# A change to a kernel

A Trainium2 kernel in Tile. Each change is traced through the code before it is run; then its result is given, and at the end why.

## The inputs

From the reference program:

~~~python
D_MODEL = 1024
BATCH = 1
SEQ = 1024
DEPTH = 1
CHUNK = 64
EPS = 1e-6
D_MIX = D_MODEL
D_A = D_MIX // 2
A_HEADS = 4
A_HEAD_DIM = D_A // A_HEADS
GMLP_BLOCK = 128
D_B = D_MIX - D_A
B_HEADS = 4
B_KEY_DIM = D_B // B_HEADS
B_VAL_DIM = D_B // B_HEADS
D_BK = B_HEADS * B_KEY_DIM
D_BV = B_HEADS * B_VAL_DIM
D_IN = 2 * D_A + 2 * D_BK + 2 * D_BV
N_GROUPS = 4
EXPERTS_PER_GROUP = 8
N_EXPERTS = N_GROUPS * EXPERTS_PER_GROUP
TOP_K_IN_GROUP = 2
D_EXPERT = D_MODEL // 2
MOE_BLOCK = 256
kernel_name = "hybrid_gmlp_hgrn2_hiermoe_block"
_drawn_inputs = setup_inputs
def setup_inputs(seed: int = 0) -> dict:
    key = jax.random.key(seed)
    ks = jax.random.split(key, 20)
    nrm = jax.random.normal
    f32 = jnp.float32
    d = D_MODEL
    return {
        "x": nrm(ks[0], (BATCH, SEQ, d), f32),
        "norm1_gain": 1.0 + 0.05 * nrm(ks[1], (DEPTH, d), f32),
        "w_in": nrm(ks[2], (DEPTH, d, D_IN), f32) * d ** -0.5,
        "gmlp_v_gain": 1.0 + 0.05 * nrm(ks[3], (DEPTH, D_A), f32),
        "gmlp_w_s": nrm(ks[4], (DEPTH, A_HEADS, GMLP_BLOCK, GMLP_BLOCK), f32) * 0.5 * GMLP_BLOCK ** -0.5,
        "gmlp_b_s": 1.0 + 0.1 * nrm(ks[5], (DEPTH, A_HEADS, GMLP_BLOCK), f32),
        "hgrn_lower_bounds": 0.1 * nrm(ks[6], (DEPTH + 1, D_BK), f32),
        "hgrn_out_gain": 1.0 + 0.05 * nrm(ks[7], (DEPTH, D_BV), f32),
        "w_out": nrm(ks[8], (DEPTH, D_MIX, d), f32) * D_MIX ** -0.5,
        "norm2_gain": 1.0 + 0.05 * nrm(ks[9], (DEPTH, d), f32),
        "w_group_router": nrm(ks[10], (DEPTH, d, N_GROUPS), f32) * d ** -0.5,
        "b_group_router": 0.01 * nrm(ks[11], (DEPTH, N_GROUPS), f32),
        "w_expert_router": nrm(ks[12], (DEPTH, d, N_EXPERTS), f32) * d ** -0.5,
        "b_expert_router": 0.01 * nrm(ks[13], (DEPTH, N_EXPERTS), f32),
        "w_gate": nrm(ks[14], (DEPTH, N_EXPERTS, d, D_EXPERT), f32) * d ** -0.5,
        "w_up": nrm(ks[15], (DEPTH, N_EXPERTS, d, D_EXPERT), f32) * d ** -0.5,
        "w_down": nrm(ks[16], (DEPTH, N_EXPERTS, D_EXPERT, d), f32) * D_EXPERT ** -0.5,
        "final_gain": 1.0 + 0.05 * nrm(ks[17], (d,), f32),
    }
def setup_inputs(seed=0):
    import zlib
    import numpy as np
    out = dict(_drawn_inputs(seed))
    spreads = {}
    factors = {'gmlp_v_gain': 3.264,
     'hgrn_lower_bounds': 4.891,
     'b_group_router': 8.0,
     'b_expert_router': 3.679}
    for name, (base, spread) in spreads.items():
        noise = np.random.default_rng([zlib.crc32(name.encode()), seed]).standard_normal(out[name].shape)
        drawn = base * np.exp(spread * noise) if base else spread * noise
        out[name] = __import__('jax').numpy.asarray(drawn.astype(out[name].dtype))
    for name, factor in factors.items():
        out[name] = (out[name] * factor).astype(out[name].dtype)
    return out
~~~

## The kernel

This version passes the check below. Parts that the changes do not touch are left out, as marked.

~~~python
from contextlib import ExitStack
import concourse.bass as bass
import concourse.tile as tile
from concourse import mybir
from concourse.bass import ds
from concourse._compat import with_exitstack
F32 = mybir.dt.float32
F32R = mybir.dt.float32r
BF16 = mybir.dt.bfloat16
I32 = mybir.dt.int32
AF = mybir.ActivationFunctionType
OP = mybir.AluOpType
AX = mybir.AxisListType
PSUM = bass.MemoryType.PSUM
DRAM = bass.MemoryType.DRAM
P = 128
S = 1024
D = 1024
KT = D // P
NT = S // P
DIN = 3072
CH = 64
H = 4
NE = 32
# ... lines 25 to 34 stand in the diff
@with_exitstack
def body(ctx, tc, x, norm1_gain, w_in, v_gain, w_s, b_s, lower, out_gain, w_out, norm2_gain,
         w_gr, b_gr, w_er, b_er, w_gate, w_up, w_down, final_gain, out):
    nc = tc.nc
    V, A, T, G = nc.vector, nc.scalar, nc.tensor, nc.gpsimd
    x2, out2 = x[0], out[0]
    w_in2, w_out2 = w_in[0], w_out[0]
    wg3, wu3, wd3 = w_gate[0], w_up[0], w_down[0]
    def bc(src, n):
        return bass.AP(tensor=src.tensor, offset=src.offset, ap=[[0, P], [1, n]])
# ... lines 45 to 51 stand in the diff
    ident = const([P, P], F32, "ident")
    V.memset(ident, 1.0)
    G.affine_select(ident, ident, pattern=[[1, P]], compare_op=OP.is_equal, fill=0.0, base=0, channel_multiplier=-1)
    upto = const([P, P], I32, "upto")
    V.memset(upto, 1)
    G.affine_select(upto, upto, pattern=[[1, P]], compare_op=OP.is_ge, fill=0, base=0, channel_multiplier=-1)
    before_f = const([P, P], F32, "before_f")
    V.memset(before_f, 1.0)
    G.affine_select(before_f, before_f, pattern=[[1, P]], compare_op=OP.is_gt, fill=0.0, base=0, channel_multiplier=-1)
    before = const([P, P], BF16, "before")
    V.tensor_copy(before, before_f)
    ones = const([P, P], BF16, "ones")
    V.memset(ones, 1.0)
    ones_f = const([P, 1], F32, "ones_f")
    V.memset(ones_f, 1.0)
    eps = const([P, 1], F32, "eps")
    V.memset(eps, EPS)
    down8 = const([P, EPG], F32, "down8")
    G.iota(down8, pattern=[[-1, EPG]], base=EPG, channel_multiplier=0, allow_small_or_imprecise_dtypes=True)
    base_row = const([P, NE], F32, "base_row")
    G.iota(base_row, pattern=[[CAP, NE]], base=0, channel_multiplier=0, allow_small_or_imprecise_dtypes=True)
    vg = const([P, 512], F32, "vg")
    nc.scalar.dma_start(vg, bc(v_gain, 512))
    og = const([P, 512], F32, "og")
    nc.scalar.dma_start(og, bc(out_gain, 512))
    bs = const([P, H, P], F32, "bs")
    nc.scalar.dma_start(bs.rearrange("p a b -> p (a b)"), bc(b_s, 512))
    wr = const([P, KT, NG + NE], F32, "wr")
    nc.scalar.dma_start(wr[:, :, 0:NG], w_gr[0].rearrange("(k p) c -> p k c", p=P))
    nc.scalar.dma_start(wr[:, :, NG:], w_er[0].rearrange("(k p) c -> p k c", p=P))
    rb = const([P, NG + NE], F32, "rb")
    nc.scalar.dma_start(rb[:, 0:NG], bc(b_gr, NG))
# ... lines 84 to 90 stand in the diff
    def bank(tag, bufs=1, dt=F32):
        return ps.tile([P, 512], dt, name=tag, tag=tag, bufs=bufs)
    wstack = ExitStack()
    wpool = wstack.enter_context(tc.tile_pool(name="wpool", bufs=9, side="left"))
    mixh = wstack.enter_context(tc.tile_pool(name="mixh", bufs=1, side="left"))
    mhi, mlo = {}, {}
    def mix_tiles(pool, k):
        mhi[k] = pool.tile([P, S], F32R, name=f"mhi{k}")
        mlo[k] = pool.tile([P, S], F32R, name=f"mlo{k}")
    for h in range(H):
        mix_tiles(mixh, 4 + h)
    n1stack = ExitStack()
    n1pool = n1stack.enter_context(tc.tile_pool(name="n1pool", bufs=1, side="right"))
    nh = n1pool.tile([P, KT, S], F32R, name="nh")
    nl = n1pool.tile([P, KT, S], F32R, name="nl")
    hst = ExitStack()
    hp = hst.enter_context(tc.tile_pool(name="hp", bufs=1, side="left"))
    g1 = hp.tile([P, D], F32, name="g1", tag="b")
    nc.scalar.dma_start(g1, bc(norm1_gain, D))
# ... lines 110 to 122 stand in the diff
    def head_src(h):
        def f(k):
            return bass.AP(tensor=w_in2.tensor, offset=w_in2.offset + k * P * DIN + 1024 + h * P,
                           ap=[[DIN, P], [512, 4], [1, P]])
        return f
    def pair_src(p):
        def f(k):
            return bass.AP(tensor=w_in2.tensor, offset=w_in2.offset + k * P * DIN + p * 256,
                           ap=[[DIN, P], [512, 2], [1, 256]])
        return f
    def rstd(ss, n, pool, name, w):
        r = pool.tile([P, w], F32, name=name)
        A.activation(r, ss, AF.Sqrt, bias=eps, scale=1.0 / n)
        V.reciprocal(r, r)
        return r
    chunk = load_chunk(head_src(0))
    for t in range(NT):
        xt = hp.tile([P, D], F32, name="xt", tag=("qe", "ke")[t % 2])
        nc.sync.dma_start(xt, rows(x2, t * P, P))
        sq = hp.tile([P, D], F32, name="n1", tag=("ki", "q")[t % 2])
        ss = hp.tile([P, 1], F32, name="ss", bufs=2)
        A.activation(sq, xt, AF.Square, accum_out=ss)
        r = rstd(ss, D, hp, "rs", 1)
        V.scalar_tensor_tensor(sq, xt, r, g1, op0=OP.mult, op1=OP.mult)
        for half in range(2):
            pt = bank("tp", 2).rearrange("p (a b) -> p a b", a=4)
            for k in range(4):
                T.transpose(pt[:, k, :], sq[:, (4 * half + k) * P:(4 * half + k + 1) * P], ident)
            hi = nh[:, 4 * half:4 * half + 4, t * P:(t + 1) * P]
            split(hi, nl[:, 4 * half:4 * half + 4, t * P:(t + 1) * P], pt)
    def mm3(acc, k, n, lh, ll, rh, rl):
        T.matmul(acc, lh, rh, start=k == 0, stop=False)
        T.matmul(acc, lh, rl, start=False, stop=False)
        T.matmul(acc, ll, rh, start=False, stop=k == n - 1)
    def proj_t(chunk, c0, half):
        acc = bank("acc", 3)
        for k in range(KT):
            hi, lo = chunk[k]
            ts = slice(512 * half, 512 * half + 512)
            mm3(acc, k, KT, hi[:, c0:c0 + P], lo[:, c0:c0 + P], nh[:, k, ts], nl[:, k, ts])
        return acc
    def proj_n(chunk, t):
        acc = bank("acc", 3)[:, :256]
        for k in range(KT):
            hi, lo = chunk[k]
# ... lines 168 to 179 stand in the diff
        V.tensor_tensor(lt[:, i], lt[:, i], lm, op=OP.subtract)
    A.activation(lt, lt, AF.Exp)
    V.tensor_tensor(lm, lt[:, 0], lt[:, 1], op=OP.add)
    V.reciprocal(lm, lm)
    lb = hp.tile([P, H], F32, name="lb")
    V.tensor_tensor(lb, lt[:, 0], lm, op=OP.mult)
    lb1 = hp.tile([P, H], F32, name="lb1")
    V.tensor_scalar(lb1, lb, -1.0, 1.0, op0=OP.mult, op1=OP.add)
    wst = const([P, H, P], F32, "wst")
    ws_n = hp.tile([P, H, P], F32, name="ws_n", tag="sq", bufs=2)
    nc.scalar.dma_start(ws_n, w_s[0].rearrange("g i j -> i g j"))
    wsp = bank("tp", 2).rearrange("p (a b) -> p a b", a=H)
    for g in range(H):
        T.transpose(wsp[:, g, :], ws_n[:, g, :], ident)
# ... lines 194 to 197 left out
    for i in range(2):
        s_t = hp.tile([P, 4, P], F32, name=f"sc{i}")
        V.memset(s_t, 0.0)
        sc.append(s_t)
    def head(h, chunk, nxt, natural_first):
        nat = hp.tile([P, NT, 2, P], F32, name="nat")
        def naturals():
            for t in range(NT):
                acc = proj_n(chunk, t)
                A.copy(nat[:, t], acc)
        if natural_first:
            naturals()
        kk = hp.tile([P, S], F32, name="kk")
        q = hp.tile([P, S], F32, name="q")
        for half in range(2):
            acc = proj_t(chunk, P, half)
            A.activation(kk[:, 512 * half:512 * half + 512], acc, AF.Sigmoid)
        for half in range(2):
            acc = proj_t(chunk, 0, half)
            qs = q[:, 512 * half:512 * half + 512]
            A.activation(qs, acc, AF.Sigmoid)
            V.tensor_tensor(qs, acc, qs, op=OP.mult)
# ... lines 220 to 222 left out
        b = hp.tile([P, S], F32, name="b")
        V.tensor_scalar(kk, kk, lb1[:, h:h + 1], lb[:, h:h + 1], op0=OP.mult, op1=OP.add)
        A.activation(b, kk, AF.Ln)
        V.tensor_scalar(kk, kk, -1.0, 1.0, op0=OP.mult, op1=OP.add)
        b8 = b.rearrange("p (c j) -> p c j", j=8)
        for j in range(1, 8):
            V.tensor_tensor(b8[:, :, j], b8[:, :, j], b8[:, :, j - 1], op=OP.add)
        tot = hp.tile([P, S // 8], F32, name="tot")
        V.tensor_copy(tot, b8[:, :, 7])
        t8 = tot.rearrange("p (c j) -> p c j", j=8)
        for j in range(1, 8):
            V.tensor_tensor(t8[:, :, j], t8[:, :, j], t8[:, :, j - 1], op=OP.add)
        b64 = b.rearrange("p (c j i) -> p c j i", j=8, i=8)
        V.tensor_tensor(b64[:, :, 1:], b64[:, :, 1:], t8[:, :, 0:7, None].to_broadcast([P, S // CH, 7, 8]), op=OP.add)
        bc64 = b.rearrange("p (c i) -> p c i", i=CH)
        b2 = b.rearrange("p (t c i) -> p t c i", c=2, i=CH)
        k2 = kk.rearrange("p (t c i) -> p t c i", c=2, i=CH)
        q2 = q.rearrange("p (t c i) -> p t c i", c=2, i=CH)
        ke = hp.tile([P, S], F32, name="ke")
        V.tensor_tensor(ke.rearrange("p (c i) -> p c i", i=CH), bc64,
                        bc64[:, :, CH // 2 - 1:CH // 2].to_broadcast([P, S // CH, CH]), op=OP.subtract)
        qe = hp.tile([P, S], F32, name="qe")
        A.activation(qe, ke, AF.Exp)
        V.tensor_tensor(qe, q, qe, op=OP.mult)
        A.activation(ke, ke, AF.Exp, scale=-1.0)
        V.tensor_tensor(ke, kk, ke, op=OP.mult)
        qo = hp.tile([P, NT, CH], F32, name="qo")
        A.activation(qo, b2[:, :, 1], AF.Exp)
        V.tensor_tensor(qo, qo, q2[:, :, 1], op=OP.mult)
        ko = hp.tile([P, NT, CH], F32, name="ko")
        V.tensor_tensor(ko, b2[:, :, 0, CH - 1:CH].to_broadcast([P, NT, CH]), b2[:, :, 0], op=OP.subtract)
        A.activation(ko, ko, AF.Exp)
        V.tensor_tensor(ko, ko, k2[:, :, 0], op=OP.mult)
# ... lines 256 to 261 left out
        V.tensor_tensor(ki, kk, ki, op=OP.mult)
# ... lines 263 to 265 left out
        V.tensor_tensor(b, q, b, op=OP.mult)
# ... lines 267 to 271 left out
        for half in range(2):
            kn = hp.tile([P, 4, P], F32, name="kn", bufs=2)
            pt = bank("tp", 2).rearrange("p (a b) -> p a b", a=4)
# ... lines 275 to 285 left out
            sm = sc[half]
            V.copy_predicated(sm, upto[:, None, :].to_broadcast([P, 4, P]), sp)
            up = bank("up").rearrange("p (a b) -> p a b", a=4)
            op = bank("op").rearrange("p (a b) -> p a b", a=4)
            for i in range(4):
                t = 4 * half + i
                vt = nat[:, t, 0]
                T.matmul(op[:, i], sm[:, i], vt, start=True, stop=state is None)
                if state is not None:
                    T.matmul(op[:, i], bt[:, t], state, start=False, stop=True)
                if t == NT - 1:
                    break
                T.matmul(up[:, i], kn[:, i], vt, start=True, stop=True)
                new = hp.tile([P, P], F32, name="state", bufs=2)
                if state is None:
                    V.tensor_copy(new, up[:, i])
                else:
                    V.scalar_tensor_tensor(new, state, dec[:, t:t + 1], up[:, i], op0=OP.mult, op1=OP.add)
                state = new
            sq = hp.tile([P, 4, P], F32, name="sq", bufs=2)
            A.activation(sq, op, AF.Square)
            ss = hp.tile([P, 4], F32, name="ss4", bufs=2)
            V.tensor_reduce(ss, sq, axis=AX.X, op=OP.add)
            r = rstd(ss, P, hp, "rs4", 4)
            for i in range(4):
                V.scalar_tensor_tensor(sq[:, i], op[:, i], r[:, i:i + 1], gs[:, 4 * half + i], op0=OP.mult, op1=OP.mult)
            pt = bank("tp", 2).rearrange("p (a b) -> p a b", a=4)
            for i in range(4):
                T.transpose(pt[:, i, :], sq[:, i], ident)
            hs = slice(512 * half, 512 * half + 512)
            split(mhi[4 + h][:, hs], mlo[4 + h][:, hs], pt.rearrange("p a b -> p (a b)"))
        return following
    for h in range(H):
        nsrc = head_src(h + 1) if h + 1 < H else pair_src(0)
        chunk = head(h, chunk, lambda: load_chunk(nsrc), h == 0)
    hst.close()
    mixg = wstack.enter_context(tc.tile_pool(name="mixg", bufs=1, side="left"))
    for g in range(H):
        mix_tiles(mixg, g)
    gst = ExitStack()
    gp = gst.enter_context(tc.tile_pool(name="gp", bufs=1, side="left"))
    def wout_src(c):
        def f(k):
            return w_out2[k * P:(k + 1) * P, c * 512:(c + 1) * 512]
        return f
    for p in range(2):
        gv = gp.tile([P, NT, 2, P], F32, name="gv")
        ss = gp.tile([P, NT * 2], F32, name="ssv")
        for t in range(NT):
            acc = proj_n(chunk, t)
            A.activation(gv[:, t], acc, AF.Gelu)
            for g in range(2):
                s_ = gp.tile([P, P], F32, name="scr", bufs=2)
                V.scalar_tensor_tensor(s_, gv[:, t, g], 1.0, gv[:, t, g], op0=OP.mult, op1=OP.mult,
                                       accum_out=ss[:, 2 * t + g:2 * t + g + 1])
        r = rstd(ss, P, gp, "rsv", NT * 2)
        for t in range(NT):
            for g in range(2):
                cc = (2 * p + g) * P
                V.scalar_tensor_tensor(gv[:, t, g], gv[:, t, g], r[:, 2 * t + g:2 * t + g + 1], vg[:, cc:cc + P],
                                       op0=OP.mult, op1=OP.mult)
        for half in range(2):
            for g in range(2):
                gg = 2 * p + g
                acc = proj_t(chunk, g * P, half)
                u = gp.tile([P, 512], F32, name="u", bufs=2)
                A.activation(u, acc, AF.Gelu)
                mp = bank("sp").rearrange("p (a b) -> p a b", a=4)
                for i in range(4):
                    T.matmul(mp[:, i], gv[:, 4 * half + i, g], wst[:, gg], start=True, stop=True)
                m = gp.tile([P, 4, P], F32, name="m", bufs=2)
                V.tensor_tensor(m, mp, bs[:, None, gg, :].to_broadcast([P, 4, P]), op=OP.add)
                V.tensor_tensor(u, u, m.rearrange("p a b -> p (a b)"), op=OP.mult)
                hs = slice(512 * half, 512 * half + 512)
                split(mhi[gg][:, hs], mlo[gg][:, hs], u)
# ... lines 361 to 424 stand in the diff
        el = small(EPG, "el")
        V.tensor_reduce(el, sel.rearrange("p g e -> p e g"), axis=AX.X, op=OP.add)
        m1, o1 = first_max(el, EPG, "a")
# ... lines 428 to 434 stand in the diff
            V.tensor_tensor(full, gob, o[:, None, :].to_broadcast([P, NG, EPG]), op=OP.mult)
# ... lines 436 to 457 stand in the diff
        V.reciprocal(w[:, 0:2], w[:, 0:2])
# ... lines 459 to 621 stand in the diff
        "w_gate", "w_up", "w_down", "final_gain"]
_OUTS = [((1, 1024, 1024), "float32")]
def kernel(**inputs):
    import numpy as _np
    import concourse.bacc as _bacc
    import concourse.tile as _tile
    from concourse import mybir as _mybir
    from concourse.bass_utils import run_bass_kernel_spmd as _run
    nc = _bacc.Bacc("TRN2", target_bir_lowering=False, num_devices=1)
    arrays, args = {}, []
    for name in _INS:
        a = _np.ascontiguousarray(inputs[name])
        arrays[f"in_{name}_dram"] = a
        args.append(nc.dram_tensor(f"in_{name}_dram", a.shape, _mybir.dt.from_np(a.dtype), kind="ExternalInput").ap())
    for i, (shape, dtype) in enumerate(_OUTS):
        dt = _mybir.dt.from_np(_np.dtype(dtype))
        args.append(nc.dram_tensor(f"out_{i}_dram", shape, dt, kind="ExternalOutput").ap())
# ... lines 639 to 642 left out
~~~

## The check

Each version is built for the chip and then run in the instruction-level simulator with its race detector on. The run must end, and the outputs must be finite and agree with the reference within bounds. A version can fail by a data race, a semaphore race, a deadlock, NaN or inf, wrong values, a read of memory that it has not written, or a refusal by the build. The simulator fills memory that was never written with NaN and refuses most reads of bytes that still belong to an earlier tile. Tile gives a tile its slot at its first write; tiles of one tag take their slots in the order in which the code first writes them, while other ready work may be reordered; a deadlock over slots is found when the kernel is built.

## Change 1, to the kernel above

~~~diff
--- before.py
+++ after.py
@@ -25,10 +25,14 @@
 NG = 4
 EPG = 8
 FE = 512
-CAP = S
 SLOTS = 128
-MAXOV = 2 * S // SLOTS
+CAP = S + SLOTS
+MAXOV = 2 * S // SLOTS + NE
 NONE = 4096
+FIXED = 3
+N256 = 2
+N128 = 11
+NRAW = 8
 EPS = 1e-6
 def rows(ap, first, n):
     return ap[first:first + n, :]
@@ -45,7 +49,7 @@
     dram = ctx.enter_context(tc.tile_pool(name="dram", bufs=1, space=DRAM))
     n2_d = dram.tile([S, D], F32, name="n2_d")
     tab_d = dram.tile([NE * CAP, 4], I32, name="tab_d")
-    y_d = dram.tile([2 * S, D], F32, name="y_d")
+    h_d = dram.tile([S, D], F32, name="h_d")
     consts = ctx.enter_context(tc.tile_pool(name="consts", bufs=1, side="left"))
     def const(shape, dt, name):
         return consts.tile(shape, dt, name=name)
@@ -84,7 +88,7 @@
     nc.scalar.dma_start(rb[:, NG:], bc(b_er, NE))
     pay = const([P, NT, 2, 4], I32, "pay")
     G.iota(pay[:, :, :, 0], pattern=[[P, NT], [0, 2]], base=0, channel_multiplier=1)
-    G.iota(pay[:, :, :, 1], pattern=[[2 * P, NT], [1, 2]], base=0, channel_multiplier=2)
+    V.memset(pay[:, :, :, 1], 0)
     V.memset(pay[:, :, :, 3], 0)
     psum = ExitStack()
     ps = psum.enter_context(tc.tile_pool(name="ps", bufs=1, space=PSUM))
@@ -110,13 +114,13 @@
     def split(hi, lo, raw):
         A.copy(hi, raw)
         V.tensor_tensor(lo, raw, hi.bitcast(F32), op=OP.subtract)
-    def load_chunk(src):
+    def load_chunk(src, pool=None):
         tiles = []
         for k in range(KT):
             r = wpool.tile([P, 512], F32, name="wraw", bufs=3)
             nc.sync.dma_start(r, src(k))
-            hi = wpool.tile([P, 512], F32R, name="whi")
-            lo = wpool.tile([P, 512], F32R, name="wlo")
+            hi = (pool or wpool).tile([P, 512], F32R, name="whi", bufs=8 if pool else 9)
+            lo = (pool or wpool).tile([P, 512], F32R, name="wlo", bufs=8 if pool else 9)
             split(hi, lo, r)
             tiles.append((hi, lo))
         return tiles
@@ -168,12 +172,16 @@
             ts = slice(P * t, P * t + P)
             mm3(acc, k, KT, nh[:, k, ts], nl[:, k, ts], hi[:, 256:512], lo[:, 256:512])
         return acc
-    l8 = hp.tile([8, P], F32, name="l8")
-    nc.scalar.dma_start(l8, lower.rearrange("l (h p) -> (l h) p", p=P))
+    l8 = hp.tile([16, P], F32, name="l8")
+    nc.scalar.dma_start(l8[0:8], lower.rearrange("l (h p) -> (l h) p", p=P))
+    nc.scalar.dma_start(l8[8:16], norm2_gain[0].rearrange("(k p) -> k p", p=P))
     lp = bank("tp", 2)
-    T.transpose(lp[:, :8], l8, ident[:8, :8])
+    T.transpose(lp[:, :16], l8, ident[:16, :16])
     lt = hp.tile([P, 2, H], F32, name="lt")
     V.tensor_copy(lt.rearrange("p a b -> p (a b)"), lp[:, :8])
+    g2c = const([P, KT], F32, "g2c")
+    V.tensor_copy(g2c, lp[:, 8:16])
+    V.tensor_tensor(wr, wr, g2c[:, :, None].to_broadcast([P, KT, NG + NE]), op=OP.mult)
     lm = hp.tile([P, H], F32, name="lm")
     V.tensor_tensor(lm, lt[:, 0], lt[:, 1], op=OP.max)
     for i in range(2):
@@ -361,64 +369,45 @@
         chunk = load_chunk(pair_src(1) if p == 0 else wout_src(0))
     gst.close()
     n1stack.close()
-    rest = ctx.enter_context(tc.tile_pool(name="rest", bufs=1, side="right"))
-    hres = []
-    for t in range(NT):
-        ht = rest.tile([P, D], F32, name=f"h{t}")
-        nc.sync.dma_start(ht, rows(x2, t * P, P))
-        hres.append(ht)
     rst = ExitStack()
-    rp = rst.enter_context(tc.tile_pool(name="rp", bufs=1, side="right"))
+    rp = rst.enter_context(tc.tile_pool(name="rp", bufs=1, side="right", reuse_waits="tile"))
     g2 = rp.tile([P, D], F32, name="g2")
     nc.scalar.dma_start(g2, bc(norm2_gain, D))
+    fill = rp.tile([P, 288], I32, name="fill")
+    V.memset(fill, NONE)
+    for i in range(NE * CAP * 4 // (P * 288)):
+        nc.gpsimd.dma_start(tab_d.rearrange("(i p r) c -> i p (r c)", p=P, r=72)[i], fill)
     korder = [4, 5, 6, 7, 0, 1, 2, 3]
-    fill = rp.tile([P, NE * CAP * 4 // P], I32, name="fill")
-    G.memset(fill, NONE)
-    pre = nc.gpsimd.dma_start(tab_d.rearrange("(p r) c -> p (r c)", p=P), fill)
-    def oproj(c, t, chunk):
-        acc = bank("acc", 3)
-        for j, k in enumerate(korder):
-            ts = slice(P * t, P * t + P)
-            hi, lo = chunk[k]
-            mm3(acc, j, KT, mhi[k][:, ts], mlo[k][:, ts], hi, lo)
-        V.tensor_tensor(hres[t][:, c * 512:(c + 1) * 512], hres[t][:, c * 512:(c + 1) * 512], acc, op=OP.add)
     asum = rp.tile([P, NE], BF16, name="asum", bufs=2)
     V.memset(asum, 0.0)
     scatters = []
-    def route(t, asum):
-        ht = hres[t]
-        n2 = rp.tile([P, D], F32, name="n2", bufs=2)
-        ss = rp.tile([P, 1], F32, name="ssr", bufs=2)
-        A.activation(n2, ht, AF.Square, accum_out=ss)
-        r = rstd(ss, D, rp, "rsr", 1)
-        V.scalar_tensor_tensor(n2, ht, r, g2, op0=OP.mult, op1=OP.mult)
-        nc.sync.dma_start(rows(n2_d, t * P, P), n2)
-        nt = rp.tile([P, KT, P], F32, name="n2t", bufs=2)
-        for half in range(2):
-            pt = bank("tp", 2).rearrange("p (a b) -> p a b", a=4)
-            for k in range(4):
-                T.transpose(pt[:, k, :], n2[:, (4 * half + k) * P:(4 * half + k + 1) * P], ident)
-            A.copy(nt[:, 4 * half:4 * half + 4], pt)
+    spacer = rp.tile([1, 1], F32, name="spacer")
+    chunk2 = load_chunk(wout_src(1), rp)
+    def oproj_mm(t, c, part, acc):
+        ts = slice(P * t, P * t + P)
+        for j in range(4 * part, 4 * part + 4):
+            k = korder[j]
+            hi, lo = (chunk, chunk2)[c][k]
+            mm3(acc, j, KT, mhi[k][:, ts], mlo[k][:, ts], hi, lo)
+    def small(w, name, dt=F32):
+        return rp.tile([P, w], dt, name=name, bufs=2)
+    def first_max(vals, n, name):
+        mx = small(1, name + "m")
+        V.tensor_reduce(mx, vals, axis=AX.X, op=OP.max)
+        oh = small(n, name + "o")
+        V.scalar_tensor_tensor(oh, vals, mx, down8[:, 0:n], op0=OP.is_equal, op1=OP.mult)
+        m2 = small(1, name + "n")
+        V.tensor_reduce(m2, oh, axis=AX.X, op=OP.max)
+        V.tensor_scalar(oh, oh, m2, None, op0=OP.is_equal)
+        return mx, oh
+    def route_logits(t, ht, hT, r):
         lg = bank("sp")[:, :NG + NE]
         for k in range(KT):
-            T.matmul(lg, nt[:, k], wr[:, k], start=k == 0, stop=k == KT - 1)
-        def small(w, name, dt=F32):
-            return rp.tile([P, w], dt, name=name, bufs=2)
+            T.matmul(lg, hT[:, k], wr[:, k], start=k == 0, stop=k == KT - 1)
         L = small(NG + NE, "L")
-        V.tensor_tensor(L, lg, rb, op=OP.add)
+        V.scalar_tensor_tensor(L, lg, r, rb, op0=OP.mult, op1=OP.add)
         gl = L[:, 0:NG]
-        def first_max(vals, n, name):
-            mx = small(1, name + "m")
-            V.tensor_reduce(mx, vals, axis=AX.X, op=OP.max)
-            oh = small(n, name + "o")
-            V.scalar_tensor_tensor(oh, vals, mx, down8[:, 0:n], op0=OP.is_equal, op1=OP.mult)
-            m2 = small(1, name + "n")
-            V.tensor_reduce(m2, oh, axis=AX.X, op=OP.max)
-            V.tensor_scalar(oh, oh, m2, None, op0=OP.is_equal)
-            return mx, oh
         gm, goh = first_max(gl, NG, "g")
-        ex = small(NG + 1, "ex")
-        V.tensor_scalar(ex[:, 0:NG], gl, gm, None, op0=OP.subtract)
         sel = rp.tile([P, NG, EPG], F32, name="sel", bufs=2)
         gob = goh[:, :, None].to_broadcast([P, NG, EPG])
         V.tensor_tensor(sel, L[:, NG:].rearrange("p (g e) -> p g e", g=NG), gob, op=OP.mult)
@@ -428,7 +417,10 @@
         el2 = small(EPG, "el2")
         V.scalar_tensor_tensor(el2, o1, -3.0e38, el, op0=OP.mult, op1=OP.add)
         m2, o2 = first_max(el2, EPG, "b")
+        ex = small(NG + 1, "ex")
+        V.tensor_scalar(ex[:, 0:NG], gl, gm, None, op0=OP.subtract)
         V.tensor_tensor(ex[:, NG:NG + 1], m2, m1, op=OP.subtract)
+        A.activation(ex, ex, AF.Exp)
         oh = []
         for i, o in enumerate((o1, o2)):
             full = rp.tile([P, NG, EPG], F32, name=f"full{i}", bufs=2)
@@ -436,22 +428,13 @@
             oh.append(full.rearrange("p g e -> p (g e)"))
         at = small(NE, "at", BF16)
         V.tensor_tensor(at, oh[0], oh[1], op=OP.add)
+        return ex, oh, at
+    def route_rank(t, asum, ex, oh, at):
         rk = bank("up")[:, :NE]
         T.matmul(rk, before, at, start=True, stop=False)
         T.matmul(rk, ones, asum, start=False, stop=True)
         new = rp.tile([P, NE], BF16, name="asum", bufs=2)
         V.tensor_tensor(new, asum, at, op=OP.add)
-        row = small(NE, "row")
-        V.tensor_tensor(row, rk, base_row, op=OP.add)
-        idx = []
-        for i in range(2):
-            scr = small(NE, "scr2")
-            rf = small(1, f"rf{i}")
-            V.scalar_tensor_tensor(scr, oh[i], 1.0, row, op0=OP.mult, op1=OP.mult, accum_out=rf)
-            ri = small(1, f"ri{i}", I32)
-            V.tensor_copy(ri, rf)
-            idx.append(ri)
-        A.activation(ex, ex, AF.Exp)
         w = small(4, "w")
         V.tensor_reduce(w[:, 0:1], ex[:, 0:NG], axis=AX.X, op=OP.add)
         V.tensor_scalar(w[:, 1:2], ex[:, NG:NG + 1], 1.0, None, op0=OP.add)
@@ -459,163 +442,341 @@
         pf = pay.bitcast(F32)
         V.tensor_tensor(pf[:, t, 0, 2:3], w[:, 0:1], w[:, 1:2], op=OP.mult)
         V.tensor_tensor(pf[:, t, 1, 2:3], pf[:, t, 0, 2:3], ex[:, NG:NG + 1], op=OP.mult)
+        row = small(NE, "row")
+        V.tensor_tensor(row, rk, base_row, op=OP.add)
         for i in range(2):
+            scr = small(NE, "scr2")
+            rf = small(1, f"rf{i}")
+            V.scalar_tensor_tensor(scr, oh[i], 1.0, row, op0=OP.mult, op1=OP.mult, accum_out=rf)
+            ri = small(1, f"ri{i}", I32)
+            V.tensor_copy(ri, rf)
+            G.memset(spacer, 0.0)
             st = nc.gpsimd.indirect_dma_start(
-                out=tab_d[:, :], out_offset=bass.IndirectOffsetOnAxis(ap=idx[i][:, :1], axis=0),
+                out=tab_d[:, :], out_offset=bass.IndirectOffsetOnAxis(ap=ri[:, :1], axis=0),
                 in_=pay[:, t, i, :], in_offset=None)
             for other in scatters:
                 tc.declare_no_dep(st.ins, other.ins, reason="every row is written once")
             scatters.append(st)
         return new
-    for t in range(NT):
-        oproj(0, t, chunk)
-    chunk = load_chunk(wout_src(1))
-    for t in range(NT):
-        oproj(1, t, chunk)
-        asum = route(t, asum)
+    man = ExitStack()
+    man.enter_context(tc.manual_schedule())
+    st8 = {}
+    def tile_h(t):
+        ht = rp.tile([P, D], F32, name="ht", bufs=3)
+        nc.scalar.dma_start(ht, rows(x2, t * P, P))
+        return ht
+    def post(t, ht):
+        n2 = rp.tile([P, D], F32, name="n2", bufs=2)
+        ss = rp.tile([P, 1], F32, name="ssr", bufs=2)
+        A.activation(n2, ht, AF.Square, accum_out=ss)
+        r = rstd(ss, D, rp, "rsr", 1)
+        return n2, r
+    def transposes(t, ht):
+        hT = rp.tile([P, KT, P], F32, name="hT", bufs=2)
+        for half in range(2):
+            pt = bank("tp", 2).rearrange("p (a b) -> p a b", a=4)
+            for k in range(4):
+                T.transpose(pt[:, k, :], ht[:, (4 * half + k) * P:(4 * half + k + 1) * P], ident)
+            A.copy(hT[:, 4 * half:4 * half + 4], pt)
+        return hT
+    hts = {0: tile_h(0), 1: tile_h(1)}
+    for t in range(NT + 1):
+        if t + 2 < NT:
+            hts[t + 2] = tile_h(t + 2)
+        if t < NT:
+            acc0 = bank("acc", 3)
+            oproj_mm(t, 0, 0, acc0)
+        if t > 0:
+            hT = transposes(t - 1, hts[t - 1])
+        if t < NT:
+            oproj_mm(t, 0, 1, acc0)
+            V.tensor_tensor(hts[t][:, 0:512], hts[t][:, 0:512], acc0, op=OP.add)
+        if t > 0:
+            n2, r = st8[t - 1]
+            rt = route_logits(t - 1, hts[t - 1], hT, r)
+        if t < NT:
+            acc1 = bank("acc", 3)
+            oproj_mm(t, 1, 0, acc1)
+            oproj_mm(t, 1, 1, acc1)
+        if t > 0:
+            asum = route_rank(t - 1, asum, *rt)
+        if t < NT:
+            V.tensor_tensor(hts[t][:, 512:], hts[t][:, 512:], acc1, op=OP.add)
+            st8[t] = post(t, hts[t])
+            n2, r = st8[t]
+            V.scalar_tensor_tensor(n2, hts[t], r, g2, op0=OP.mult, op1=OP.mult)
+            nc.gpsimd.dma_start(rows(n2_d, t * P, P), n2)
+            nc.gpsimd.dma_start(rows(h_d, t * P, P), hts[t])
+    def col(w, name, dt=F32):
+        return const([NE, w], dt, name)
     cp = bank("sp")
-    T.matmul(cp[:NE, 0:1], asum, ones[:, 0:1], start=True, stop=True)
-    cnt = const([NE, 1], I32, "cnt")
-    nb = const([NE, 1], F32, "nb")
-    V.tensor_scalar(cnt, cp[:NE, 0:1], -1.0, None, op0=OP.add)
-    V.tensor_single_scalar(cnt, cnt, 7, op=OP.arith_shift_right)
-    V.tensor_scalar(nb, cnt, 0.0, None, op0=OP.max)
+    T.matmul(cp[:NE, 0:NE], ones[:, 0:NE], asum, start=True, stop=True)
+    T.matmul(cp[:NE, 64:65], asum, ones[:, 0:1], start=True, stop=True)
+    ecol = col(1, "ecol")
+    erow = col(NE, "erow")
+    jj = col(MAXOV, "jj")
+    key, keyr, frow, fcol = col(1, "key"), col(NE, "keyr"), col(NE, "frow"), col(1, "fcol")
+    G.iota(ecol, pattern=[[0, 1]], base=0, channel_multiplier=1, allow_small_or_imprecise_dtypes=True)
+    G.iota(erow, pattern=[[1, NE]], base=0, channel_multiplier=0, allow_small_or_imprecise_dtypes=True)
+    G.iota(jj, pattern=[[1, MAXOV]], base=0, channel_multiplier=0, allow_small_or_imprecise_dtypes=True)
+    for src, f in ((ecol, fcol), (erow, frow)):
+        V.tensor_scalar(f, src, float(FIXED), 65536.0, op0=OP.is_lt, op1=OP.mult)
+        V.tensor_tensor(f, f, src, op=OP.subtract)
+    V.scalar_tensor_tensor(key, cp[:NE, 64:65], 32.0, fcol, op0=OP.mult, op1=OP.add)
+    V.scalar_tensor_tensor(keyr, cp[:NE, 0:NE], 32.0, frow, op0=OP.mult, op1=OP.add)
+    fx = col(1, "fx")
+    fxr = col(NE, "fxr")
+    V.tensor_scalar(fx, ecol, float(FIXED), -32.0, op0=OP.is_lt, op1=OP.mult)
+    V.tensor_scalar(fxr, erow, float(FIXED), -32.0, op0=OP.is_lt, op1=OP.mult)
+    V.scalar_tensor_tensor(key, cp[:NE, 64:65], fx, key, op0=OP.mult, op1=OP.add)
+    V.tensor_tensor(fxr, cp[:NE, 0:NE], fxr, op=OP.mult)
+    V.tensor_tensor(keyr, keyr, fxr, op=OP.add)
+    pos = col(1, "pos")
+    gt = col(NE, "gt")
+    V.tensor_scalar(gt, keyr, key, None, op0=OP.is_gt)
+    V.tensor_reduce(pos, gt, axis=AX.X, op=OP.add)
+    poh = col(NE, "poh")
+    V.tensor_scalar(poh, erow, pos, None, op0=OP.is_equal)
+    op_ = bank("op")
+    T.matmul(op_[:1, 0:NE], ecol, poh, start=True, stop=True)
+    ordi = const([1, NE], I32, "ordi")
+    V.tensor_copy(ordi, op_[:1, 0:NE])
+    cap = col(1, "cap")
+    c2 = col(1, "c2")
+    V.tensor_scalar(cap, pos, float(FIXED + N256 + N128), 64.0, op0=OP.is_lt, op1=OP.mult)
+    V.tensor_scalar(c2, pos, float(FIXED + N256), 128.0, op0=OP.is_lt, op1=OP.mult)
+    V.tensor_tensor(cap, cap, c2, op=OP.add)
+    V.tensor_scalar(c2, pos, float(FIXED), -128.0, op0=OP.is_lt, op1=OP.mult)
+    V.tensor_tensor(cap, cap, c2, op=OP.add)
+    V.tensor_scalar(cap, cap, 64.0, None, op0=OP.add)
+    nbi = col(1, "nbi", I32)
+    nb = col(1, "nb")
+    V.tensor_tensor(nb, cp[:NE, 64:65], cap, op=OP.subtract)
+    V.tensor_scalar(nbi, nb, float(SLOTS - 1), 0.0, op0=OP.add, op1=OP.max)
+    V.tensor_single_scalar(nbi, nbi, 7, op=OP.arith_shift_right)
+    V.tensor_copy(nb, nbi)
     pp = bank("up")
     T.matmul(pp[:NE, 0:1], before_f[:NE, :NE], nb, start=True, stop=True)
-    lo = const([NE, 2], F32, "lo")
+    lo = col(2, "lo")
     V.tensor_copy(lo[:, 0:1], pp[:NE, 0:1])
     V.tensor_tensor(lo[:, 1:2], lo[:, 0:1], nb, op=OP.add)
-    jj = const([NE, MAXOV], F32, "jj")
-    G.iota(jj, pattern=[[1, MAXOV]], base=0, channel_multiplier=0, allow_small_or_imprecise_dtypes=True)
-    ecol = const([NE, 1], F32, "ecol")
-    G.iota(ecol, pattern=[[0, 1]], base=0, channel_multiplier=1, allow_small_or_imprecise_dtypes=True)
-    ind = const([NE, MAXOV], F32, "ind")
-    tm = const([NE, MAXOV], F32, "tm")
+    ind = col(MAXOV, "ind")
+    tm = col(MAXOV, "tm")
     V.tensor_scalar(ind, jj, lo[:, 0:1], None, op0=OP.is_ge)
     V.tensor_scalar(tm, jj, lo[:, 1:2], None, op0=OP.is_lt)
     V.tensor_tensor(ind, ind, tm, op=OP.mult)
-    V.tensor_scalar(tm, jj, lo[:, 0:1], None, op0=OP.subtract)
-    er = const([NE, 1], F32, "er")
-    V.tensor_scalar(er, ecol, float(CAP), float(SLOTS), op0=OP.mult, op1=OP.add)
-    V.tensor_scalar(tm, tm, float(SLOTS), er, op0=OP.mult, op1=OP.add)
-    V.tensor_tensor(tm, tm, ind, op=OP.mult)
+    V.tensor_scalar(tm, jj, lo[:, 0:1], float(SLOTS), op0=OP.subtract, op1=OP.mult)
+    er = col(1, "er")
+    V.scalar_tensor_tensor(er, ecol, float(CAP), cap, op0=OP.mult, op1=OP.add)
+    V.scalar_tensor_tensor(tm, tm, er, ind, op0=OP.add, op1=OP.mult)
     ovp = bank("op")
     T.matmul(ovp[:1, 0:MAXOV], ecol, ind, start=True, stop=True)
-    T.matmul(ovp[:1, 32:32 + MAXOV], ones_f[:NE], tm, start=True, stop=True)
-    T.matmul(ovp[:1, 64:65], ones_f[:NE], nb, start=True, stop=True)
-    ovi = const([1, 65], I32, "ovi")
+    T.matmul(ovp[:1, 64:64 + MAXOV], ones_f[:NE], tm, start=True, stop=True)
+    T.matmul(ovp[:1, 128:129], ones_f[:NE], nb, start=True, stop=True)
+    ovi = const([1, 129], I32, "ovi")
     V.memset(ovi, 0)
     V.tensor_copy(ovi[:, 0:MAXOV], ovp[:1, 0:MAXOV])
-    V.tensor_copy(ovi[:, 32:32 + MAXOV], ovp[:1, 32:32 + MAXOV])
-    V.tensor_copy(ovi[:, 64:65], ovp[:1, 64:65])
+    V.tensor_copy(ovi[:, 64:64 + MAXOV], ovp[:1, 64:64 + MAXOV])
+    V.tensor_copy(ovi[:, 128:129], ovp[:1, 128:129])
     rst.close()
     wstack.close()
     psum.close()
     est = ExitStack()
     ep = est.enter_context(tc.tile_pool(name="ep", bufs=1, side="left", reuse_waits="tile"))
-    eps_ = est.enter_context(tc.tile_pool(name="eps", bufs=1, space=PSUM, reuse_waits="tile"))
+    ps2 = est.enter_context(tc.tile_pool(name="ps2", bufs=1, space=PSUM, reuse_waits="tile"))
     xgs = []
-    for i in range(2):
+    for i in range(4):
         xt = ep.tile([P, D], F32, name=f"xg{i}")
         V.memset(xt, 0.0)
         xgs.append(xt)
-    yscat = []
-    def granule(src):
-        r = ep.tile([P, 2048], F32, name="eraw", bufs=9)
-        nc.sync.dma_start(r, src)
-        parts = []
-        for c in range(2):
-            hi = ep.tile([P, 1024], F32R, name="ehi", bufs=4)
-            lo = ep.tile([P, 1024], F32R, name="elo", bufs=4)
-            split(hi, lo, r[:, 1024 * c:1024 * c + 1024])
-            parts.append((hi, lo))
-        return parts
-    def expert(n, row0, wgs, wus, wds, in_loop=False):
-        sl = ep.tile([P, 4], I32, name="sl", bufs=3)
-        nc.gpsimd.dma_start(sl, row0)
-        xg = xgs[n % 2]
-        nc.gpsimd.indirect_dma_start(
-            out=xg, out_offset=None, in_=n2_d[:, :],
-            in_offset=bass.IndirectOffsetOnAxis(ap=sl[:, 0:1], axis=0), bounds_check=S - 1, oob_is_err=False)
-        xh = ep.tile([P, KT, P], F32R, name="xh", bufs=2)
-        xl = ep.tile([P, KT, P], F32R, name="xl", bufs=2)
-        xv = xg.rearrange("p (c k) -> p k c", k=KT)
-        for half in range(2):
-            pt = eps_.tile([P, 4, P], F32, name="xt", bufs=2)
+    nblk = [0]
+    SP, POOL = mybir.EngineType.SP, mybir.EngineType.Pool
+    def acc2():
+        return ps2.tile([P, 512], F32, name="acc2", bufs=6)
+    def tp2():
+        return ps2.tile([P, 4, P], F32, name="tp2", bufs=2)
+    def slots(st, row, m):
+        sl = ep.tile([P, 4], I32, name="sl", bufs=8)
+        nc.sync.dma_start(sl[:m], tab_d[row, :])
+        st["sl"].append((sl, m))
+    def gather(st):
+        for sl, m in st["sl"]:
+            xg = xgs[nblk[0] % 4]
+            nblk[0] += 1
+            nc.gpsimd.indirect_dma_start(
+                out=xg[:m], out_offset=None, in_=n2_d[:, :],
+                in_offset=bass.IndirectOffsetOnAxis(ap=sl[:m, 0:1], axis=0), bounds_check=S - 1, oob_is_err=False)
+            st["xg"].append(xg)
+    def xT(st):
+        for (sl, m), xg in zip(st["sl"], st["xg"]):
+            xh = ep.tile([P, KT, P], F32R, name="xh", bufs=3)
+            xl = ep.tile([P, KT, P], F32R, name="xl", bufs=3)
+            xv = xg.rearrange("p (c k) -> p k c", k=KT)
+            for half in range(2):
+                pt = tp2()
+                for k in range(4):
+                    T.transpose(pt[:, k, :m], xv[:m, 4 * half + k, :], ident[:m, :m])
+                hs = slice(4 * half, 4 * half + 4)
+                split(xh[:, hs, :m], xl[:, hs, :m], pt[:, :, :m])
+            st["x"].append((xh, xl))
+    def hT_(st):
+        for (sl, m), hh in zip(st["sl"], st["h"]):
+            hv = hh.rearrange("p (c k) -> p k c", k=4)
+            pt = tp2()
             for k in range(4):
-                T.transpose(pt[:, k, :], xv[:, 4 * half + k, :], ident)
-            hs = slice(4 * half, 4 * half + 4)
-            split(xh[:, hs], xl[:, hs], pt)
-        def project(src, name):
-            acc = eps_.tile([P, FE], F32, name=name, tag=name, bufs=1)
-            w3 = src.rearrange("(p k) f -> p k f", k=KT)
-            for half in range(2):
-                parts = granule(w3[:, 4 * half:4 * half + 4, :].rearrange("p k f -> p (k f)"))
-                for k in range(4):
-                    kk = 4 * half + k
-                    hi, lo = parts[k // 2]
-                    fs = slice((k % 2) * FE, (k % 2 + 1) * FE)
-                    mm3(acc, kk, KT, xh[:, kk], xl[:, kk], hi[:, fs], lo[:, fs])
-            return acc
-        ga = project(wgs, "ga")
-        hh = ep.tile([P, FE], F32, name="hh", bufs=2)
-        A.activation(hh, ga, AF.Silu)
-        ua = project(wus, "ua")
-        V.tensor_tensor(hh, ua, hh, op=OP.mult)
-        hv = hh.rearrange("p (c k) -> p k c", k=4)
-        pt = eps_.tile([P, 4, P], F32, name="htp", bufs=1)
-        for k in range(4):
-            T.transpose(pt[:, k, :], hv[:, k, :], ident)
-        hhi = ep.tile([P, 4, P], F32R, name="hhi", bufs=2)
-        hlo = ep.tile([P, 4, P], F32R, name="hlo", bufs=2)
-        split(hhi, hlo, pt)
-        ya = [eps_.tile([P, 512], F32, name=f"ya{c}") for c in range(2)]
-        w3 = wds.rearrange("(p k) d -> p k d", k=4)
-        for half in range(2):
-            parts = granule(w3[:, 2 * half:2 * half + 2, :].rearrange("p k d -> p (k d)"))
-            for k in range(2):
-                kk = 2 * half + k
-                hi, lo = parts[k]
+                T.transpose(pt[:, k, :m], hv[:m, k, :], ident[:m, :m])
+            hhi = ep.tile([P, 4, P], F32R, name="hhi", bufs=3)
+            hlo = ep.tile([P, 4, P], F32R, name="hlo", bufs=3)
+            split(hhi[:, :, :m], hlo[:, :, :m], pt[:, :, :m])
+            st["hT"].append((hhi, hlo))
+    def w_ap(w, e, k):
+        src = w[e] if isinstance(e, int) else w[ds(e, 1)].rearrange("o r c -> (o r) c")
+        return src.rearrange("(p k) c -> p (k c)", k=k)
+    def raw(st, which, half):
+        w, k = ((wg3, 8), (wu3, 8), (wd3, 4))[which]
+        r = ep.tile([P, 2048], F32, name="eraw", bufs=NRAW)
+        nc.sync.dma_start(r, w_ap(w, st["e"], k)[:, 2048 * half:2048 * half + 2048])
+        return r
+    def esplit(r, c):
+        hi = ep.tile([P, 1024], F32R, name="ehi", bufs=4)
+        lo = ep.tile([P, 1024], F32R, name="elo", bufs=4)
+        split(hi, lo, r[:, 1024 * c:1024 * c + 1024])
+        return hi, lo
+    def unit_mm(st, which, q, hi, lo):
+        if q == 0:
+            n = 2 if which == 2 else 1
+            st["acc"][which] = [[acc2() for _ in range(n)] for _ in st["sl"]]
+        for b, (sl, m) in enumerate(st["sl"]):
+            acc = st["acc"][which][b]
+            if which < 2:
+                xh, xl = st["x"][b]
+                for k in range(2):
+                    kk = 2 * q + k
+                    fs = slice(k * FE, (k + 1) * FE)
+                    mm3(acc[0][:m], kk, KT, xh[:, kk, :m], xl[:, kk, :m], hi[:, fs], lo[:, fs])
+            else:
+                hhi, hlo = st["hT"][b]
                 for c in range(2):
                     cs = slice(c * 512, c * 512 + 512)
-                    mm3(ya[c], kk, 4, hhi[:, kk], hlo[:, kk], hi[:, cs], lo[:, cs])
-        y = ep.tile([P, D], F32, name="y", bufs=2)
-        wt = sl.bitcast(F32)[:, 2:3]
-        for c in range(2):
-            A.mul(y[:, c * 512:(c + 1) * 512], ya[c], wt)
-        st = nc.gpsimd.indirect_dma_start(
-            out=y_d[:, :], out_offset=bass.IndirectOffsetOnAxis(ap=sl[:, 1:2], axis=0),
-            in_=y, in_offset=None, bounds_check=2 * S - 1, oob_is_err=False)
-        if not in_loop:
-            for other in yscat:
-                tc.declare_no_dep(st.ins, other.ins, reason="every row is written once")
-            yscat.append(st)
-    for e in range(NE):
-        expert(e, tab_d[e * CAP:e * CAP + SLOTS, :], wg3[e], wu3[e], wd3[e])
-    n_ov = nc.values_load(ovi[:, 64:65], min_val=0, max_val=MAXOV)
+                    mm3(acc[c][:m], q, 4, hhi[:, q, :m], hlo[:, q, :m], hi[:, cs], lo[:, cs])
+    def unit_post(st, which, q):
+        if q < 3:
+            return
+        for b, (sl, m) in enumerate(st["sl"]):
+            acc = st["acc"][which][b]
+            if which == 0:
+                hh = ep.tile([P, FE], F32, name="hh", bufs=3)
+                A.activation(hh[:m], acc[0][:m], AF.Silu)
+                st["h"].append(hh)
+            elif which == 1:
+                hh = st["h"][b]
+                V.tensor_tensor(hh[:m], acc[0][:m], hh[:m], op=OP.mult)
+            else:
+                y = ep.tile([P, D], F32, name="y", bufs=2)
+                wt = sl.bitcast(F32)[:m, 2:3]
+                for c in range(2):
+                    A.mul(y[:m, c * 512:(c + 1) * 512], acc[c][:m], wt)
+                nc.gpsimd.indirect_dma_start(
+                    out=h_d[:, :], out_offset=bass.IndirectOffsetOnAxis(ap=sl[:m, 0:1], axis=0),
+                    in_=y[:m], in_offset=None, bounds_check=S - 1, oob_is_err=False, compute_op=OP.add)
+    def new_step(e):
+        return dict(e=e, sl=[], xg=[], x=[], h=[], hT=[], acc={})
+    steps = []
+    for s_ in range(NE):
+        cap_ = SLOTS if s_ < FIXED else 256 if s_ < FIXED + N256 else 128 if s_ < FIXED + N256 + N128 else 64
+        steps.append((s_, [(o, min(SLOTS, cap_ - o)) for o in range(0, cap_, SLOTS)]))
+    sts = {}
+    def start_step(s_):
+        n, blocks = steps[s_]
+        if s_ < FIXED:
+            e, base = s_, s_ * CAP
+        else:
+            e = nc.values_load(ordi[:, s_:s_ + 1], engines=[SP], min_val=0, max_val=NE - 1)
+            base = e * CAP
+        st = sts[s_] = new_step(e)
+        for o, m in blocks:
+            slots(st, slice(base + o, base + o + m) if s_ < FIXED else ds(base + o, m), m)
+    units = []
+    for s_ in range(NE + 1):
+        if s_ < NE:
+            units += [("G", s_, 0, q) for q in range(2)]
+        if s_ > 0:
+            units += [("hT", s_ - 1)]
+        if s_ < NE:
+            units += [("G", s_, 0, q) for q in range(2, 4)]
+        if s_ > 0:
+            units += [("D", s_ - 1, 2, q) for q in range(4)]
+        if s_ + 1 < NE:
+            units += [("xT", s_ + 1)]
+        if s_ < NE:
+            units += [("U", s_, 1, q) for q in range(4)]
+    wunits = [u for u in units if len(u) == 4]
+    raws, splits = {}, {}
+    LOADS, SPLITS = 2 * NRAW, 3
+    def ensure(i, ahead_split):
+        for j in range(i, min(i + LOADS, len(wunits))):
+            _, s_, which, q = wunits[j]
+            if j not in raws:
+                if s_ not in sts:
+                    start_step(s_)
+                if q % 2 == 0:
+                    raws[j] = raw(sts[s_], which, q // 2)
+                else:
+                    raws[j] = raws[j - 1]
+        for j in range(i, min(i + SPLITS + 1, len(wunits))):
+            if j not in splits:
+                splits[j] = esplit(raws[j], wunits[j][3] % 2)
+    ensure(0, 0)
+    gather(sts[0])
+    xT(sts[0])
+    i = 0
+    for u in units:
+        if u[0] == "hT":
+            hT_(sts[u[1]])
+        elif u[0] == "xT":
+            xT(sts[u[1]])
+        else:
+            ensure(i, 0)
+            _, s_, which, q = u
+            if which == 0 and q == 0 and s_ + 1 < NE:
+                if s_ + 1 not in sts:
+                    start_step(s_ + 1)
+                gather(sts[s_ + 1])
+            unit_mm(sts[s_], which, q, *splits[i])
+            unit_post(sts[s_], which, q)
+            i += 1
+    man.close()
+    n_ov = nc.values_load(ovi[:, 128:129], min_val=0, max_val=MAXOV)
     with tc.For_i(0, n_ov, 1) as j:
-        e = nc.values_load(ovi[:, ds(j, 1)], engines=[mybir.EngineType.SP], min_val=0, max_val=NE - 1)
-        r0 = nc.values_load(ovi[:, ds(j + 32, 1)], engines=[mybir.EngineType.Pool], min_val=0, max_val=NE * CAP - SLOTS)
-        def pick(w):
-            return w[ds(e, 1)].rearrange("o r c -> (o r) c")
-        expert(0, tab_d[ds(r0, SLOTS), :], pick(wg3), pick(wu3), pick(wd3), in_loop=True)
+        e = nc.values_load(ovi[:, ds(j, 1)], engines=[SP], min_val=0, max_val=NE - 1)
+        r0 = nc.values_load(ovi[:, ds(j + 64, 1)], engines=[SP], min_val=0, max_val=NE * CAP - SLOTS)
+        st = new_step(e)
+        slots(st, ds(r0, SLOTS), SLOTS)
+        nblk[0] = 0
+        gather(st)
+        xT(st)
+        for which in range(3):
+            if which == 2:
+                hT_(st)
+            for q in range(4):
+                if q % 2 == 0:
+                    r = raw(st, which, q // 2)
+                unit_mm(st, which, q, *esplit(r, q % 2))
+                unit_post(st, which, q)
     est.close()
     fst = ExitStack()
-    fp = fst.enter_context(tc.tile_pool(name="fp", bufs=3, side="left"))
+    fp = fst.enter_context(tc.tile_pool(name="fp", bufs=4, side="left"))
     fg = fp.tile([P, D], F32, name="fg", bufs=1)
     nc.scalar.dma_start(fg, bc(final_gain, D))
-    yv = y_d.rearrange("(t p k) d -> t p (k d)", p=P, k=2)
     for t in range(NT):
-        yt = fp.tile([P, 2 * D], F32, name="yt")
-        nc.sync.dma_start(yt, yv[t])
-        V.tensor_tensor(yt[:, :D], yt[:, :D], yt[:, D:], op=OP.add)
-        V.tensor_tensor(yt[:, :D], yt[:, :D], hres[t], op=OP.add)
+        yt = fp.tile([P, D], F32, name="yt")
+        nc.sync.dma_start(yt, rows(h_d, t * P, P))
         ss = fp.tile([P, 1], F32, name="fss")
-        A.activation(yt[:, D:], yt[:, :D], AF.Square, accum_out=ss)
+        ot = fp.tile([P, D], F32, name="ot")
+        A.activation(ot, yt, AF.Square, accum_out=ss)
         r = rstd(ss, D, fp, "frs", 1)
-        ot = fp.tile([P, D], F32, name="ot")
-        V.scalar_tensor_tensor(ot, yt[:, :D], r, fg, op0=OP.mult, op1=OP.mult)
-        nc.sync.dma_start(rows(out2, t * P, P), ot)
+        V.scalar_tensor_tensor(ot, yt, r, fg, op0=OP.mult, op1=OP.mult)
+        nc.scalar.dma_start(rows(out2, t * P, P), ot)
     fst.close()
 _INS = ["x", "norm1_gain", "w_in", "gmlp_v_gain", "gmlp_w_s", "gmlp_b_s", "hgrn_lower_bounds", "hgrn_out_gain",
         "w_out", "norm2_gain", "w_group_router", "b_group_router", "w_expert_router", "b_expert_router",
~~~

### Trace

1. Hunks in order.
- Constants: `CAP` 1152, `MAXOV` 48, new `FIXED`, `N256`, `N128`, `NRAW`.
- `y_d` becomes `h_d` [1024, 1024]; `pay[:, :, :, 1]` is zeroed.
- `load_chunk` takes a pool; tags `whi`, `wlo` get 8 slots there.
- `l8` grows to 16 rows; `g2c` scales `wr` in place.
- `rest` and `hres` go; in `rp`, `fill` becomes [128, 288], and `rp` gains `chunk2`, `ht`, `hT`, `spacer`.
- Routing is split into `route_logits` and `route_rank`, under `tc.manual_schedule()`.
- New tile loop, with `ht` at `bufs=3` and stores to `n2_d` and `h_d`.
- New ranking (`key`, `pos`, `ordi`, `cap`), `ovi` [1, 129]; banks `sp`, `op`, `up`.
- Expert pipeline: tags `sl` 8, `eraw` 8, `ehi`/`elo` 4, PSUM `acc2` 6, `tp2` 2, accumulating scatter into `h_d`.
- The final norm reads `h_d`.

2. Table fill. 32·1152·4 = 147456 words, and 128·288 = 36864, so there are 4 DMAs. The view has 4·128·72 = 36864 rows = `NE * CAP`, so every row is written with 4096 before the scatters.

3. `l8` and `g2c`. Rows 0:8 and 8:16 are each written by a DMA; the transpose gives `lp[:, :16]`. `g2c[p, k]` = gain[k·128+p], which matches `wr` loaded as `(k p) c -> p k c`. Logits are (h·(g2·wr))·r + rb, the same product as before.

4. Space in the routing phase, per partition. `wpool`: `wraw` 6 KiB, `whi` and `wlo` 36 KiB. `mixh` and `mixg`: 64 KiB. `consts`: about 14 KiB. `rp`: `chunk2` 32, `g2` 4, `ht` 12, `n2` 8, `hT` 8, `fill` 1.1, small tiles about 3, total 68 KiB. The sum is about 188 KiB against about 208 usable, so it fits. `chunk` stays in the 9 `wpool` slots while `chunk2` uses `rp`; neither needs the other's release.

5. The `ht` slots. The prologue `hts = {0: tile_h(0), 1: tile_h(1)}` takes two slots. The loop opens with `if t + 2 < NT: hts[t + 2] = tile_h(t + 2)`.
- t=0: `ht2` is written by its DMA and takes the third slot. `ht0` gets both adds, `post`, and the stores to `n2_d` and `h_d`. `transposes` is skipped because `t > 0` is false.
- t=1: the first statement writes `ht3`, which needs a slot. `ht0`, `ht1` and `ht2` hold all three.
- `ht0` is still to be read by `transposes(t - 1, hts[t - 1])`, which stands after that statement in the same trip. `ht1` and `ht2` live longer still.
- t=3 repeats this with `ht5` against `ht2`, `ht3`, `ht4`; t=5 with `ht7` against `ht4`, `ht5`, `ht6`. From t=6 no tile is added.

Four tiles are live in code order against three slots.

6. Does that wait close a cycle, or only stall? The load is `nc.scalar.dma_start(ht, ...)`, so it stands in ScalarE's stream, and the Trainium skill, in "DMA: Bandwidth & Descriptors", says a DMA's semaphore wait is taken on the issuing sequencer before dispatch. `ht0` is released only after all eight of its transposes:
- half 0 writes one `tp` slot, half 1 the other (`bank("tp", 2)`);
- the last earlier `tp` users are the transposes in `head` and their readers, all earlier in code order, so both slots are free;
- TensorE first runs `oproj_mm(1, 0, 0, acc0)`, which needs an `acc` slot: `acc0` and `acc1` of trip 0 hold two of three and are read by VectorE adds in trip 0.

So at t=1 all eight transposes can finish without the `A.copy(hT...)` that stand behind the blocked DMA. `route_logits` receives `ht` but never reads it. The run-time waits do not cycle at t=1.

7. The middle trip, t=2. `ht4` waits on `ht1`'s transposes in trip 2. Their `tp` slots are freed by the two `A.copy` of trip 1, which precede this DMA on ScalarE. `ht1`'s adds, `Square`, scale and stores all belong to trip 1. So with engines running independently the wait is a stall, and step 5's count alone does not give a hang on the chip.

8. The build is a separate question. A slot is given at the first write. Outside a manual block the scheduler may pull the ready transposes ahead of the waiting DMA. This loop, though, runs inside `man.enter_context(tc.manual_schedule())`, whose name says that the code order is kept, and in that order the write of `ht3` comes before the last reader of each tile holding a slot. If that order binds all engines, no slot can be given and the build stops on a slot deadlock. If it binds each engine's queue only, steps 6 and 7 resolve it. The printed lines show the over-subscription on every schedule.

9. Do other tags ask for a slot before the holder's last reader?
- `eraw`: `ensure(0, 0)` covers units 0..15, 8 raws for 8 slots. `ensure(1)` reaches unit 16, an even `q` (order G0 ×4, U0 ×4, G1 ×4, D0 ×4, U1), needing a ninth; raw 0's readers, splits 0 and 1, are already issued, since `ensure(0)` split units 0..3. It fits.
- `ehi`/`elo`: splits i..i+3 are live, and `unit_mm` of i−1 precedes `ensure(i)`; four of four.
- `xh`: `xT(s+1)` precedes U(s); steps 3 and 4 have two blocks each, so `xT(4)` wants 2 while step 3 holds 2 until U3. That is 4 against `bufs=3`. The fourth tile's `split` sits on ScalarE and VectorE ahead of the `esplit` for U3's later units: splits are issued three ahead, so at D2 q3 `ensure` has split U3 q0..q2, and q3's split comes after `xT(4)`. U3 q3 reads step 3's `xh`, needs that split, and that split is queued behind the `A.copy` waiting for an `xh` slot.

10. Following that cycle. `FIXED`=3 and `N256`=2 give `cap_` 256 for s_=3 and 4, two blocks each. For s_=3 the units run G3 q0,q1, hT2, G3 q2,q3, D2 q0..3, `xT(4)`, U3 q0..3. Step 2's `xh` is freed after U2, so step 4's first block gets a slot. The second needs one of step 3's tiles, read last by `unit_mm` at U3 q3 (`kk` 6, 7). That needs `splits` of U3 q3, issued in `ensure` at U3 q0, so `A.copy(hi, raw)` lies behind the blocked `A.copy(xh...)` in ScalarE's queue, which the Trainium skill's "PSUM — Partial Sum Buffer" calls strict FIFO. With code order kept even per engine, this wait never ends.

11. Remaining places. PSUM `acc2` 6 + `tp2` 2 = 8 banks. The `[:m]` slices are written before being read. The accumulating scatters all name `h_d[:, :]` with no `declare_no_dep`, so they are tracked in order.

12. Weighing. The `xh`/`xl` cycle of step 10 holds under either reading of the manual order, and the `ht` over-subscription may stop the build earlier in the same way. Both are slot deadlocks found at build, ahead of any race or value fault. The forecast is a deadlock.

Verdict before the run: it deadlocks (chance of passing: 7 in 100).

### Result

The version deadlocked.

~~~text
DeadlockException: Deadlock detected!
Tile xh_5561 (needed by I-5568, InstTensorCopy from kernel.py::115) is waiting for a slot of tag 'xh' (without tag= or offset=, a tile's tag is its name) of pool 'ep' (bufs=3); all of that tag's slots are held by xh_5312, xh_5328, xh_5545.
Tile eraw_5641 (needed by I-5642, InstDMACopy from kernel.py::638) is waiting for a slot of tag 'eraw' (without tag= or offset=, a tile's tag is its name) of pool 'ep' (bufs=8); all of that tag's slots are held by eraw_5294, eraw_5369, eraw_5391, eraw_5428, eraw_5471, eraw_5505, eraw_5527, eraw_5607.
If the tiles on a line above must be live at the same time, raise bufs= for their tag or give some of them another tag.
  line 800, in kernel: with _tile.TileContext(nc) as tc:
~~~

## Trying a fix

Step 10 found it. `xh_5312` and `xh_5328` are the two blocks of `s_`=3, `xh_5545` the first of 4, and `xh_5561` the fourth for `bufs=3`. `eraw_5641` waits behind the same stalled splits. Four slots are needed, for `xl` too.

~~~diff
--- before.py
+++ after.py
@@ -610,6 +610,6 @@
     def xT(st):
         for (sl, m), xg in zip(st["sl"], st["xg"]):
-            xh = ep.tile([P, KT, P], F32R, name="xh", bufs=3)
-            xl = ep.tile([P, KT, P], F32R, name="xl", bufs=3)
+            xh = ep.tile([P, KT, P], F32R, name="xh", bufs=4)
+            xl = ep.tile([P, KT, P], F32R, name="xl", bufs=4)
             xv = xg.rearrange("p (c k) -> p k c", k=KT)
             for half in range(2):
~~~

Two adjacent steps hold at most 2 + 2 blocks, so `xT(4)` completes and the `esplit` for U3 can free `eraw`. The patch adds 8 KiB per partition: `ep` reaches about 170 KiB and `consts` about 14, under 208. `hh`, `hhi`, `sl` and `acc2` release their slots in code order. The main risk is a race or a wrong value in the accumulating scatters or the new ranking, which the deadlock would have hidden. Chance of passing: 76 in 100.

The patched version passed the check.

The run confirms that four slots for `xh` and `xl` end the deadlock, and that the forecast's risk of a race or wrong value behind it did not show; the patched version was not run on a chip. It did not test the space figures or whether `xl` alone would have been short. The patch cures the fault and adds no order; it gives up 8 KiB per partition and keeps the pipeline whole.

## Why change 1 failed

The rule is Tile's: a tile takes its slot at its first write and keeps it until its last access, here its last reader, has run. Where each engine keeps its code order, if the last reader of every tile holding a slot needs an instruction queued behind the waiting write on the same engine, none of them can ever run.

Before the change nothing could close this cycle. `expert` took one block, so one `xh` and one `xl`, and all their readers in `project` were written before the next expert's tiles, so `bufs=2` was enough. The new `units` list puts `xT` of the next step ahead of U of this one, and `N256` = 2 makes two neighbouring steps of two blocks each. Four is the largest live count, at `xT(4)`; `xT(3)` and `xT(5)` reach three.

On a chip. The build stops while the instructions are being ordered, so no program exists and nothing reaches a chip.

The trace in hindsight. The forecast was right. Steps 9 and 10 decided it. Two sentences on `ht` are false: step 12's "Both are slot deadlocks found at build" holds only for `xh`/`xl`, and step 8's "over-subscription on every schedule" holds only in code order, since `ht3` gets its slot once `ht0`'s transposes have run. Step 8 rested on a guess at what `tc.manual_schedule()` binds, and step 12 kept the `ht` count as a possible earlier stop. The message names no `ht` tile, and the patched version passes with `ht` at `bufs=3`, so steps 6 and 7 held: a stall, not a cycle. Step 6 leaned on left-out lines of `head` only lightly, for its free `tp` slots. Step 9's `eraw` count also stands: the patched version leaves `NRAW` at 8.

To carry over. In a software pipeline that prepares step s+1's tiles before step s's last reader, count the live tiles of each tag at the worst pair of neighbouring steps (here two two-block steps), and check whether, where each engine keeps its code order, the holder's last reader needs an instruction written after the blocked write on the same engine.
